# A change to a kernel

A Trainium2 kernel in Tile. Each change is traced through the code before it is run; then its result is given, and at the end why.

## The inputs

From the reference program:

~~~python
D_MODEL = 1024
BATCH = 1
SEQ = 2048
DEPTH = 1
CTX_LEN = 256
GRID_W = 64
ATT_HEADS = 8
ATT_KV_HEADS = 2
ATT_GROUP = ATT_HEADS // ATT_KV_HEADS
ATT_HEAD_DIM = 64
ATT_WIDTH = ATT_HEADS * ATT_HEAD_DIM
ATT_KV_WIDTH = ATT_KV_HEADS * ATT_HEAD_DIM
AXIS_DIM = ATT_HEAD_DIM // 2
ROPE_THETA = 10000.0
Q_BLOCK = 128
HG_HEADS = 4
HG_HEAD_DIM = 128
HG_WIDTH = HG_HEADS * HG_HEAD_DIM
MIX_WIDTH = ATT_WIDTH + HG_WIDTH
CHUNK = 64
D_FF = ((8 * D_MODEL // 3 + 255) // 256) * 256
EPS = 1e-6
IN_SIZES = (ATT_WIDTH, ATT_KV_WIDTH, ATT_KV_WIDTH, HG_WIDTH, HG_WIDTH, HG_WIDTH, HG_WIDTH, HG_WIDTH)
IN_COLS = sum(IN_SIZES)
IN_SPLIT_IDX = tuple(int(v) for v in np.cumsum(IN_SIZES)[:-1])
kernel_name = "hymba_gqa_hgrn2_prefix_dit_block"
_drawn_inputs = setup_inputs
def setup_inputs(seed: int = 0) -> dict:
    key = jax.random.key(seed)
    ks = jax.random.split(key, 17)
    nrm = lambda k, shape, s: jax.random.normal(k, shape, jnp.float32) * s
    return {
        "x": nrm(ks[0], (BATCH, SEQ, D_MODEL), 1.0),
        "c": nrm(ks[1], (BATCH, D_MODEL), 1.0),
        "ctx": nrm(ks[2], (BATCH, CTX_LEN, D_MODEL), 1.0),
        "c_ctx": nrm(ks[3], (D_MODEL,), 1.0),
        "w_mod": nrm(ks[4], (DEPTH, D_MODEL, 6 * D_MODEL), 0.5 * D_MODEL ** -0.5),
        "b_mod": nrm(ks[5], (DEPTH, 6 * D_MODEL), 0.02),
        "g_norm1": 1.0 + nrm(ks[6], (DEPTH, D_MODEL), 0.02),
        "w_in": nrm(ks[7], (DEPTH, D_MODEL, IN_COLS), D_MODEL ** -0.5),
        "g_q": 1.0 + nrm(ks[8], (DEPTH, ATT_HEAD_DIM), 0.02),
        "g_k": 1.0 + nrm(ks[9], (DEPTH, ATT_HEAD_DIM), 0.02),
        "lb_raw": nrm(ks[10], (DEPTH + 1, 2, HG_WIDTH), 0.5),
        "g_hg": 1.0 + nrm(ks[11], (DEPTH, HG_HEAD_DIM), 0.02),
        "w_out": nrm(ks[12], (DEPTH, MIX_WIDTH, D_MODEL), MIX_WIDTH ** -0.5),
        "g_norm2": 1.0 + nrm(ks[13], (DEPTH, D_MODEL), 0.02),
        "w_gu": nrm(ks[14], (DEPTH, D_MODEL, 2 * D_FF), D_MODEL ** -0.5),
        "w_down": nrm(ks[15], (DEPTH, D_FF, D_MODEL), D_FF ** -0.5),
        "g_final": 1.0 + nrm(ks[16], (D_MODEL,), 0.02),
    }
def setup_inputs(seed=0):
    import zlib
    import numpy as np
    out = dict(_drawn_inputs(seed))
    spreads = {}
    factors = {'ctx': 8.0,
     'c_ctx': 7.014,
     'g_norm1': 8.0,
     'g_q': 8.0,
     'g_k': 8.0,
     'lb_raw': 8.0,
     'g_hg': 8.0,
     'g_norm2': 8.0,
     'g_final': 2.861}
    for name, (base, spread) in spreads.items():
        noise = np.random.default_rng([zlib.crc32(name.encode()), seed]).standard_normal(out[name].shape)
        drawn = base * np.exp(spread * noise) if base else spread * noise
        out[name] = __import__('jax').numpy.asarray(drawn.astype(out[name].dtype))
    for name, factor in factors.items():
        out[name] = (out[name] * factor).astype(out[name].dtype)
    return out
~~~

## The kernel

This version passes the check below. Parts that the changes do not touch are left out, as marked.

~~~python
from contextlib import ExitStack
import numpy as np
import concourse.bass as bass
import concourse.tile as tile
from concourse import mybir
from concourse._compat import with_exitstack
F32 = mybir.dt.float32
F32R = mybir.dt.float32r
I32 = mybir.dt.int32
AF = mybir.ActivationFunctionType
ALU = mybir.AluOpType
AX = mybir.AxisListType
P = 128
D = 1024
KT = D // P
T = 2048
NC_TOK = 256
NTOK = T + NC_TOK
DFF = 2816
NFF = DFF // P
# ... lines 21 to 27 left out
SP = 1
# ... lines 29 to 41 left out
LEFT = ("A11", "A12", "A22", "S1", "S2", "S3", "S4")
RIGHT = ("T1", "T2", "T3", "T4")
# ... lines 44 to 53 left out
def block_kernel(ctx: ExitStack, tc: tile.TileContext, a: dict, out: bass.AP, dbg=None):
    nc = tc.nc
    PSUM = bass.MemoryType.PSUM
    f32v = lambda t: t.bitcast(F32)
    def pool(stack, name, bufs=1, space=None, side=None):
        kw = dict(name=name, bufs=bufs, reuse_waits="tile", side=side)
        if space is not None:
            kw["space"] = space
        return stack.enter_context(tc.tile_pool(**kw))
# ... lines 63 to 79 left out
    NHF = NFF // 2
    s_hid = [{n: dram(f"s_hid{j}{n}", [NHF, P, 512]) for n in LEFT} for j in range(2)]
    s_wt = {n: dram(f"s_w{n}", [NHF, P, 512]) for n in RIGHT}
# ... lines 83 to 105 left out
    def columns(sp, ps, name, srcs, dst, tag="rw"):
        n = sum(v.shape[0] for v in srcs)
        rw = sp.tile([P, 512], F32, tag=tag, name=f"rw_{name}", **({"bufs": QE} if tag == "qe" else {}))[:32, :P]
# ... lines 109 to 112 left out
        pt = ps.tile([P, 512], F32, tag="t", name=f"pt_{name}")
        nc.tensor.transpose(pt[:, :n], rw[:n], ident[:n, :n])
        nc.vector.tensor_copy(dst, pt[:, :n])
    with ExitStack() as st:
# ... lines 117 to 126 left out
        columns(sm, ps_t, "b", [a["b_mod"][0, :2 * D].rearrange("(k p) -> k p", p=P)], bcol)
# ... lines 128 to 160 left out
        lr = sm.tile([P, 2, 8], F32, name="lr", bufs=1)
        columns(sm, ps_t, "lb", [a["lb_raw"][l].rearrange("d (h p) -> (d h) p", p=P) for l in range(2)],
                lr.rearrange("p a k -> p (a k)"))
        lm = sm.tile([P, 8], F32, name="lm", bufs=1)
        nc.vector.tensor_tensor(lm, lr[:, 0, :], lr[:, 1, :], op=ALU.max)
        for l in range(2):
            nc.vector.tensor_tensor(lr[:, l, :], lr[:, l, :], lm, op=ALU.subtract)
        nc.scalar.activation(lr, lr, AF.Exp)
        nc.vector.tensor_tensor(lm, lr[:, 0, :], lr[:, 1, :], op=ALU.add)
        nc.vector.reciprocal(lm, lm)
        for l in range(2):
            nc.vector.tensor_tensor(lbc[:, l, :], lr[:, l, :], lm, op=ALU.mult)
    with ExitStack() as st:
        pool(st, "rowpad", side="right").tile([P, 96], F32, name="rowpad")
        wst_p = pool(st, "wst", 1, side="right")
        w_pools = [pool(st, "wA", 1), pool(st, "wB", 1, side="right")]
# ... lines 177 to 183 left out
        xp = ExitStack()
        xpp = pool(xp, "xp", 4, side="right")
        xp2 = pool(xp, "xp2", 1, side="right")
        ps_mm = pool(st, "ps_mm", 4, PSUM)
        nchunk = [0]
        def load_w(pieces):
# ... lines 190 to 193 left out
            for c0, n in pieces:
                nc.sync.dma_start(ws[:, :, o:o + n],
                                  a["w_in"][0, :, c0:c0 + n].rearrange("(k p) c -> p k c", p=P))
# ... lines 197 to 210 left out
        with ExitStack() as p1:
            ps_x = pool(p1, "ps_x", 4, PSUM)
            xh = pool(p1, "xh", 2)
            for gr in list(range(1, NTOK // 256)) + [0]:
                if gr == 0:
                    xp.close()
                    hTc = pool(st, "hTc", side="right")
                    hT[0] = [hTc.tile([P, KT, 256], F32R, name=f"hT{w}0") for w in "hl"]
                    xp2 = pool(p1, "xp3", 2, side="right")
# ... lines 220 to 223 left out
                for j in range(2):
                    xt = (xpp if gr else xp2).tile([P, D], F32, tag="xt", name=f"xt{gr}_{j}")
                    nc.sync.dma_start(xt, src[j * P:(j + 1) * P, :])
                    if gr:
                        jk = xp2.tile([P, D], F32, tag="jk", name=f"jk{gr}_{j}")
# ... lines 229 to 232 left out
                    rs = rstd_from(sm, ss, D, 1, f"x{gr}_{j}")
# ... lines 234 to 240 left out
                for kk in range(KT // 2):
                    pt = ps_x.tile([P, 512], F32, tag="t", name=f"xT{gr}_{kk}")
                    for i in range(2):
                        for j, xt in enumerate(xs):
                            k = 2 * kk + i
                            nc.tensor.transpose(pt[:, i * 256 + j * P:i * 256 + (j + 1) * P],
                                                xt[:, k * P:(k + 1) * P], ident)
                    hh = xh.tile([P, 512], F32, tag="h", name=f"h{gr}_{kk}")
                    for i in range(2):
                        k = 2 * kk + i
                        cs = slice(i * 256, (i + 1) * 256)
                        if kk == 1:
                            nc.scalar.activation(hh[:, cs], pt[:, cs], AF.Identity,
                                                 scale=modc[:, mo, k:k + 1], bias=modc[:, mo + 1, k:k + 1])
                        else:
                            nc.vector.tensor_scalar(hh[:, cs], pt[:, cs], modc[:, mo, k:k + 1],
# ... lines 257 to 262 left out
        evF = pool(st, "evF", 1, side="right")
        qp = pool(st, "qp", 1, side="right")
# ... lines 265 to 291 left out
        def mm_cols(pm, w, b, c0):
            n = sizes[b]
            for k in range(KT):
                for i, (wi, hi) in enumerate(((0, 0), (0, 1), (1, 0))):
                    nc.tensor.matmul(pm[:, :n], w[wi][:, k, c0:c0 + P], hT[b][hi][:, k, :],
                                     start=(k == 0 and i == 0), stop=(k == KT - 1 and i == 2))
        def mm_rows(pm, w, b, j):
            for k in range(KT):
                for i, (wi, hi) in enumerate(((0, 0), (1, 0), (0, 1))):
# ... lines 301 to 313 left out
        def jobs_f(h, w):
            t0 = 0
            for b, n in enumerate(sizes):
# ... lines 317 to 328 left out
        def tiles_of(ctx_too):
            t = 0
            for b, n in enumerate(sizes):
# ... lines 332 to 371 left out
        def qk_side(t, c):
# ... lines 373 to 409 left out
            if isq:
# ... lines 411 to 415 left out
                pt = ps_q.tile([P, 512], F32R, tag="pq", name=f"p{name}")
                for i in range(4):
                    half, pr = i // 2, i % 2
                    o = (1 - half) * n + pr * P
                    nc.tensor.transpose(pt[:, i * P:(i + 1) * P], sk[:, o:o + P], identr)
                nc.scalar.activation(sk, f32v(pt), AF.Copy)
# ... lines 422 to 425 left out
            else:
# ... lines 427 to 432 left out
                pt = ps_q.tile([P, 512], F32R, tag="pq", name=f"p{name}")
                for g in range(2):
                    nc.tensor.transpose(pt[:, g * P:(g + 1) * P], sk[:, g].rearrange("p a d -> p (a d)"),
                                        identr)
                nc.scalar.activation(sf[:, :256], f32v(pt[:, :256]), AF.Copy)
# ... lines 438 to 440 left out
        def first_maxima():
            k0, kq = (w_pools[(len(steps) - 2) % 2].tile([P, KT, 256], F32R, tag=t, name=f"early{t}")
# ... lines 443 to 474 left out
        side = []
# ... lines 476 to 478 left out
        def pump(n):
            if mqueue and next(mqueue[0], 0) == 0:
                mqueue.pop(0)
            since[0] += 1
            if side and len(active) < n and since[0] >= SP:
                active.append(side.pop(0))
                since[0] = 0
            for gen in list(active):
                if next(gen, 0) == 0:
                    active.remove(gen)
        ones_of = lambda c0: [(c0, 256)]
        steps = [None, None,
# ... lines 491 to 493 left out
        steps += [(jobs_f, h, [(C_FF + h * P, P), (C_FB + h * P, P)]) for h in range(NH)]
        steps += [(jobs_i, c, ones_of(C_I + c * 256)) for c in range(2)]
        mods = list(range(8, 24))
        kv, hq = jobs_kv(0, first[0]), jobs_hq(0, first[1])
        for b in range(4):
            for gen, n in ((kv, 4 if b < 3 else 6), (hq, 2)):
                if b == 3 and gen is hq:
                    next(kv, 0)
                    w = load_w(steps[2][2])
                for _ in range(n):
                    next(gen)
        next(hq, 0)
        side += [qk_side(t, None) for t in range(NTOK // P)]
        order = ExitStack()
        order.enter_context(tc.manual_schedule(engines={mybir.EngineType.PE}))
        for i in range(2, len(steps)):
            f, c, _ = steps[i]
            wn = None
            if i in (3, 4):
                side += [qk_side(t + 2, c0) for t in range(NCH) for c0 in (i - 3,)]
# ... lines 514 to 516 left out
            if i == len(steps) - 2:
# ... lines 518 to 522 left out
            if i == len(steps) - 1:
                early = first_maxima()
            for n, _ in enumerate(f(c, w)):
                if i == len(steps) - 1 and n > 2:
                    next(early, 0)
                if n == 1 and i + 1 < len(steps):
                    wn = load_w(steps[i + 1][2])
# ... lines 530 to 534 left out
        while side or active or mqueue:
            pump(PUMP)
        order.close()
    with ExitStack() as st:
        kvp = pool(st, "kvp", 1, side="right")
        qpl = pool(st, "qpl", 1, side="right")
        sm = pool(st, "sma", 3, side="right")
        pp = pool(st, "pp", 6, side="right")
        op = pool(st, "op", 1, side="right")
        ps_st = pool(st, "ps_st", 3, PSUM, side="right")
        ps_av = pool(st, "ps_av", 1, PSUM, side="right")
        hst = ExitStack()
# ... lines 547 to 554 left out
        class Unit:
# ... lines 556 to 562 left out
            def load(self):
                h, u, n = self.h, self.u, self.n
                self.F = up.tile([P, 512, 2], F32, tag="F", name=f"F{h}{u}", bufs=1)
                nc.sync.dma_start(self.F[:, :n, :].rearrange("p t d -> p (t d)"),
                                  s_f[h][:, self.t0 * 2:(self.t0 + n) * 2])
                if u:
                    self.q = up.tile([P, 512], F32, tag="q", name=f"q{h}{u}", bufs=1)
                    nc.sync.dma_start(self.q, s_hq[h][:, (u - 1) * 512:u * 512])
            def prepare(self):
                h, u, n, F = self.h, self.u, self.n, self.F
                M = up.tile([P, 512], F32, tag="M", name=f"M{h}{u}_0", bufs=4)
                C = up.tile([P, 512], F32, tag="C", name=f"C{h}{u}_0", bufs=4)
                pair = "p (j s) -> p j s"
                nc.scalar.activation(M[:, :n].rearrange(pair, s=2), strided(F[:], 0, [[4, n // 2], [3, 2]]),
                                     AF.Identity, scale=-1.0, bias=1.0)
                nc.scalar.activation(C[:, :n].rearrange(pair, s=2), strided(F[:], 1, [[4, n // 2], [1, 2]]),
                                     AF.Identity, scale=-1.0, bias=1.0)
                self.M, self.C, self.T = M, C, F
                if u:
                    self.A = kp.tile([P, 512], F32, tag="A", name=f"A{h}{u}", bufs=6)
                    self.Q = kp.tile([P, 2, 512], F32, tag="Q", name=f"Q{h}{u}", bufs=6)
                    self.kk = up.tile([P, 512], F32, tag="o", name=f"kk{h}{u}", bufs=2)
                    nc.gpsimd.tensor_tensor(self.kk, M, C, op=ALU.add)
                    for d in range(2):
                        getattr(nc, QI).tensor_tensor(self.Q[:, 1 - d, :], self.q, F[:, :, d], op=ALU.mult)
            def diagonal(self):
# ... lines 589 to 592 left out
                nc.scalar.activation(self.A, pa, AF.Copy)
# ... lines 594 to 604 left out
            def level(self, pa=None):
                h, u, n, lv, M, C, Tt = self.h, self.u, self.n, self.lv, self.M, self.C, self.T
                hs = 1 << lv
                nb = n // hs
                if u:
                    nc.vector.copy_predicated(
                        self.A.rearrange("p (c i t) -> p c i t", i=2, t=64),
# ... lines 612 to 614 left out
                C2 = up.tile([P, 512], F32, tag="C", name=f"C{h}{u}_{lv + 1}", bufs=4)
                g4 = nb // 4
                odim = [[4 * hs, g4], [3 * hs, 2], [1, hs]]
                if nb >= 4:
# ... lines 619 to 624 left out
                    nc.scalar.activation(strided(M2[:], hs, cdim), strided(C[:], hs, cdim), AF.Copy)
                    nc.scalar.activation(strided(C2[:], 0, odim), strided(C[:], 0, odim), AF.Copy)
                if u:
                    Q4 = self.Q.rearrange("p d (j s h) -> p d j s h", s=2, h=hs)
                    T3 = Tt[:, :nb, :].rearrange("p (j s) d -> p j s d", s=2)
                    sh = [P, nb // 2, hs]
                    nc.gpsimd.tensor_tensor(Q4[:, 1, :, 1, :], Q4[:, 1, :, 1, :],
                                            T3[:, :, 0, 0][:, :, None].to_broadcast(sh), op=ALU.mult)
                    nc.gpsimd.tensor_tensor(Q4[:, 0, :, 0, :], Q4[:, 0, :, 0, :],
                                            T3[:, :, 1, 1][:, :, None].to_broadcast(sh), op=ALU.mult)
                T2 = up.tile([P, nb // 2, 2], F32, tag=f"T{lv}", name=f"T{h}{u}_{lv}",
                             bufs=8 if lv == 6 else 2)
                nc.vector.tensor_reduce(T2, Tt[:, :nb, :].rearrange("p (j s) d -> p j d s", s=2),
                                        axis=AX.X, op=ALU.mult)
                self.M, self.C, self.T = M2, C2, T2
                self.lv += 1
            def keys(self, d):
                h, u = self.h, self.u
                pk = ps_h.tile([P, 512], F32, tag="h", name=f"pk{h}{u}{d}")
                for c in range(self.nch):
                    src = (self.M, self.C)[(c + d) % 2]
# ... lines 646 to 668 left out
        class Readout:
# ... lines 670 to 686 left out
            def output(self, u):
                h, A, Q = self.h, self.units[u].A, self.units[u].Q
                po = self.po = ps_h.tile([P, 512], F32, tag="h", name=f"po{h}{u}")
                for c in range(3, -1, -1):
                    g = (u - 1) * 4 + c
                    cs = slice(c * P, (c + 1) * P)
                    nc.tensor.matmul(po[:, cs], A[:, cs], self.V[:, g + 2, :], start=True, stop=False)
                    nc.tensor.matmul(po[:, cs], Q[:, 1, cs], self.S[:, g + 2, :], start=False, stop=False)
                    nc.tensor.matmul(po[:, cs], Q[:, 0, cs], self.states.pop(g), start=False, stop=True)
# ... lines 696 to 710 left out
        class Recurrence:
            def __init__(self):
                self.lanes, self.made, self.ctx = {}, {}, {}
                self.V, self.S, self.heads = {}, {}, {}
                self.starts = {1 + 7 * (n // 2) + 3 * (n % 2): n for n in range(4 * NH)}
                self.beside, self.late = iter(()), None
                self.plan = {}
                for n in range(4 * NH):
                    r, h = 8 + 7 * (n // 2) + 3 * (n % 2), n // 4
                    self.at(r, 0, self.close, n, 0)
                    self.at(r, 1, self.close, n, 1)
# ... lines 722 to 728 left out
                    else:
                        self.at(r, 2, self.forward, n)
                        self.at(r, 4, self.readout, h)
                        steps = [(self.chain, 4), (self.output, 4), (self.chain, 3), (self.output, 3),
# ... lines 733 to 735 left out
                        for (f, u), (d, j) in zip(steps, places):
                            self.at(r + d, j, f, h, u)
            def at(self, r, j, f, *args):
                assert (r, j) not in self.plan
                self.plan[r, j] = f, args
# ... lines 741 to 744 left out
            def context(self, h):
                c = self.ctx[h] = Unit(h, 0)
                c.load()
# ... lines 748 to 753 left out
            def close(self, n, d):
                self.made[n].keys(d)
# ... lines 756 to 760 left out
            def forward(self, n):
                self.made[n].forward(self.V[n // 4], self.S[n // 4])
            def readout(self, h):
                self.heads[h] = Readout(h, self.V[h], self.S[h],
                                        {u: self.made[4 * h + u - 1] for u in range(1, 5)}, self.ctx[h])
# ... lines 766 to 771 left out
            def begin(self, r):
                n = self.starts.get(r)
                if n is not None:
                    self.lanes[n % 2] = self.made[n]
# ... lines 776 to 778 left out
                if n is not None:
                    self.made[n] = Unit(n // 4, n % 4 + 1)
                    self.made[n].load()
# ... lines 782 to 784 left out
            def step(self, r, j):
                if self.late is not None and (r, j) in self.plan:
                    self.flush()
                if (r, j) in self.plan:
                    f, args = self.plan.pop((r, j))
                    f(*args)
                if r in self.starts:
                    u = self.made[self.starts[r]]
# ... lines 793 to 816 left out
        class Item:
            def __init__(self, n, qt, g):
                self.n, self.qt, self.g = n, qt, g
                self.nm = f"{qt}_{g}"
                self.pairs, self.sums, self.av = {}, {}, None
            def load(self):
                self.qa = qpl.tile([P, 512], F32R, tag="qa", name=f"qa{self.nm}", bufs=3)
                src = s_q[self.g][self.qt]
                for dup in range(2):
                    nc.sync.dma_start(f32v(self.qa[dup * 64:(dup + 1) * 64, :]),
                                      src[0].rearrange("d h x -> d (h x)"))
# ... lines 828 to 830 left out
            def chunk(self, c):
                if c == 0:
                    self.mn = sm.tile([P, 4, 5], F32, tag="mn", name=f"mn{self.nm}")
                s = ps_mx.tile([P, 512], F32, tag="x", name=f"mx{self.nm}_{c}")
# ... lines 835 to 847 left out
                if c == 17:
                    self.neg = sm.tile([P, 4], F32, tag="neg", name=f"neg{self.nm}")
                    nc.vector.tensor_reduce(self.neg, self.mn, axis=AX.X, op=ALU.min)
            def maxima(self):
                pm = ps_h.tile([P, 512], F32, tag="h", name=f"pn{self.nm}")
                nc.tensor.transpose(pm[:4, :P], self.neg, ident)
                mr = sm.tile([4, P], F32R, tag="mr", name=f"mr{self.nm}", bufs=2)
# ... lines 855 to 857 left out
            def scores(self, k):
                nm = f"{self.nm}_{k}"
                p = k // 2
                if k % 2 == 0:
                    self.pairs[p] = pp.tile([P, 1024], F32, tag="p", name=f"p{self.nm}_{p}")
                s = ps_st.tile([P, 512], F32, tag="s", name=f"s{nm}")
# ... lines 864 to 871 left out
            def add(self, p):
                t = self.sums[p // 3] = op.tile([P, 1024], F32, tag="ps", name=f"ps{self.nm}_{p}")
                nc.gpsimd.tensor_tensor(t, self.pairs[p - 1], self.pairs[p], op=ALU.add)
            def products(self, k0):
                if k0 == 0:
                    self.av = ps_av.tile([P, 512], F32, tag="av", name=f"av{self.nm}")
# ... lines 878 to 885 left out
                for n, t in enumerate((self.sums.pop(b), self.pairs[3 * b + 2])):
# ... lines 887 to 891 left out
            def drain(self):
                self.ot = op.tile([P, 256], F32, tag="ot", name=f"ot{self.nm}")
                nc.scalar.activation(self.ot, self.av[:, :256], AF.Copy)
                self.li = op.tile([P, P], F32, tag="li", name=f"li{self.nm}")
                nc.vector.reciprocal(self.li, self.av[:, 256:384])
            def finish(self, ps, tag):
                pb = ps.tile([P, 512], F32, tag=tag, name=f"pb{self.nm}")
                for e in range(2):
                    nc.tensor.matmul(pb[:, e * P:(e + 1) * P], pick[:, e, :], self.li, start=True, stop=True)
                oo = op.tile([P, 256], F32, tag="oo", name=f"oo{self.nm}")
# ... lines 902 to 924 left out
        chunks, loads = {}, {}
# ... lines 926 to 931 left out
        border = ExitStack()
        border.enter_context(tc.manual_schedule(engines={mybir.EngineType.SP, mybir.EngineType.PE, mybir.EngineType.DVE}))
        items[0].load()
        nc.sync.dma_start(f32v(KS[0]), s_k[0])
        items[1].load()
# ... lines 937 to 943 left out
        for x in range(-6, 0):
            for n, c in chunks.pop(x):
# ... lines 946 to 948 left out
        outputs = {k for k, (f, _) in rec.plan.items() if f == rec.output}
        for x in range(NKT * NIT + 1):
            n, k = divmod(x, NKT)
            item = items[n] if n < NIT else None
            if item is None:
                rec.begin(2 * NIT)
                assert not chunks and not rec.lanes and not rec.plan and rec.late is None
# ... lines 956 to 958 left out
                border.close()
                hst.close()
                p5 = ctx.enter_context(ExitStack())
                ep = pool(p5, "ep", 3)
                wop = pool(p5, "wop")
                wo = [[wop.tile([P, D], F32R, name=f"wo{w}{k}") for w in "hl"] for k in range(KT)]
                gate1 = wop.tile([P, D], F32, name="gate1")
# ... lines 966 to 969 left out
                for k in range(KT):
                    ws = wsp.tile([P, D], F32, tag="ws", name=f"wos{k}")
# ... lines 972 to 975 left out
                nc.sync.dma_start(gate1, rows_bcast(modrow[0, 2 * D:3 * D]))
                mixed = {}
                def mix_token(t):
                    rw = slice(t * P, (t + 1) * P)
                    mx = mp.tile([P, D], F32, tag="mix", name=f"mix{t}")
# ... lines 981 to 987 left out
                    pt = ps_mt.tile([P, 512], F32, tag="t", name=f"mt{t}")
                    for i in range(4):
                        nc.tensor.transpose(pt[:, i * P:(i + 1) * P], mx[:, 512 + i * P:512 + (i + 1) * P], ident)
                    for kk, (src, eng) in enumerate(((mx[:, :512], nc.gpsimd), (pt, nc.vector))):
# ... lines 992 to 1004 left out
            if x == NKT:
                border.close()
                border.enter_context(tc.manual_schedule(engines={mybir.EngineType.PE, mybir.EngineType.DVE}))
            if k == 6 and n + 2 < NIT:
                items[n + 2].load()
# ... lines 1010 to 1014 left out
            for m, c in chunks.pop(x, ()):
# ... lines 1016 to 1020 left out
            made = iter(())
            for hr, j in STEPS.get(k, ()):
# ... lines 1023 to 1028 left out
                if j != 5:
                    next(rec.beside, 0)
                else:
                    made = rec.round()
# ... lines 1033 to 1036 left out
            pending.append(made)
            if k % BATCH == LAGT - 1:
                made = [m for m in pending]
                pending.clear()
                for m in made:
                    next(m, 0)
# ... lines 1043 to 1045 left out
                for m in made:
                    next(m, 0)
    with ExitStack() as st:
        sm = pool(st, "smf", 4, side="right")
        pool(st, "padf", side="right").tile([P, 32], F32, name="padf")
        vA = pool(st, "vA", 8 * KT // 2, side="right")
        tmp = pool(st, "tmp", 10, side="right")
        ps0 = pool(st, "ps0", 4, PSUM, "right")
        t512 = lambda n: tmp.tile([P, 512], F32, tag="x", name=n)
        KH = KT // 2
        raw, V = {}, {}
        serial = [0]
        def slot(pl, dt=F32R):
            serial[0] += 1
            return pl.tile([P, 512], dt, tag="x", name=f"x{serial[0]}")
        def parts(name, src, eng, ph, pl):
            hi, lo = slot(ph), slot(pl)
# ... lines 1063 to 1067 left out
        def project_token(t):
            rw = slice(t * P, (t + 1) * P)
            mh, ml = mixed.pop(t)
            xn = [t512(f"xn{t}{hf}") for hf in range(2)]
            x1 = mp.tile([P, D], F32, tag="x1", name=f"x1_{t}")
# ... lines 1073 to 1076 left out
            for hf in range(2):
                cs = slice(hf * 512, (hf + 1) * 512)
                py = ps_y.tile([P, 512], F32, tag="y", name=f"y{t}_{hf}")
                for k in range(KT):
                    for i, (m, w) in enumerate(((mh, wo[k][0]), (mh, wo[k][1]), (ml, wo[k][0]))):
# ... lines 1082 to 1086 left out
                if hf == 0 and (t + 1) % NCH != NCH // 2:
                    mix_token((t + 1) % NCH)
            nc.sync.dma_start(s_x1[rw, :], x1)
            s1 = sm.tile([P, 1], F32, tag="ss", name=f"ss1_{t}")
            nc.vector.tensor_tensor(s1, ss[:, 0:1], ss[:, 1:2], op=ALU.add)
            rs = rstd_from(sm, s1, D, 1, f"x2_{t}")
            for hf in range(2):
                nc.vector.tensor_scalar(xn[hf], x1[:, hf * 512:(hf + 1) * 512], rs, None, op0=ALU.mult)
            return xn
        def normed_block(blk, xns):
            tb = blk % 2
            for k in range(KT):
                pt = ps0.tile([P, 512], F32, tag="b", name=f"nt{blk}_{k}")
                for j in range(4):
# ... lines 1101 to 1107 stand in the diff
                    nc.vector.tensor_scalar(x, pt, modc[:, 4, k:k + 1], modc[:, 5, k:k + 1],
                                            op0=ALU.mult, op1=ALU.add)
                if blk < 2:
                    nc.sync.dma_start(s_h2[blk][:, k, :], x)
                else:
                    raw[r, tb, kr] = x
                if blk == 2:
                    parts(("B11", "B21")[r], x, nc.vector if k % 2 else nc.gpsimd, vA, vA)
                if k % 2:
                    yield
        def early_sums():
            for (r, tb), (r0, tb0), (r1, tb1) in (((0, 0), (0, 1), (0, 0)), ((0, 1), (1, 1), (0, 1))):
                for k in range(KH):
                    nc.vector.tensor_tensor(raw[r, tb, k], raw[r0, tb0, k], raw[r1, tb1, k], op=ALU.subtract)
                yield
        before = iter(())
        early = iter(())
        for blk in (2, 3, 0, 1):
            xns = []
            for j in range(4):
                xns.append(project_token(blk * 4 + j))
                if j < 2:
                    next(before, 0)
                    next(before, 0)
                else:
                    next(early, 0)
            before = normed_block(blk, xns)
            if blk == 3:
                early = early_sums()
        p5.close()
        wraw = pool(st, "wraw", 2, side="right")
        vB = pool(st, "vB", 6 * KH, side="right")
        ps1 = pool(st, "ps1", 4, PSUM, "right")
        bank = lambda n, p: p.tile([P, 512], F32, tag="b", name=n)
        def build(pair):
            def diff(x, y):
                t = t512(f"d{serial[0]}_{len(V)}")
                nc.vector.tensor_tensor(t, x, y, op=ALU.subtract)
                return t
            if pair == 0:
                V.clear()
                for tb in range(2):
                    for k in range(KT):
                        x = raw[k // KH, tb, k % KH] = slot(vA, F32)
                        nc.sync.dma_start(x, s_h2[tb][:, k, :])
                    yield
                for r, n in enumerate(("B11", "B21")):
                    for k in range(KH):
                        parts(n, raw[r, 0, k], nc.vector, vA, vA)
                    yield
                for _ in early_sums():
                    yield
            T1 = [raw.pop((0, 0, k)) for k in range(KH)]
            for t in T1:
                parts("T1", t, nc.gpsimd if pair else nc.vector, vB, vB)
            yield
            T2 = T1
            for k, t in enumerate(T1):
                nc.vector.tensor_tensor(t, raw[1, 1, k], t, op=ALU.subtract)
            for t in T2:
                parts("T2", t, nc.vector, vB, vB)
            yield
            for k in range(KH):
                parts("B22", raw.pop((1, 1, k)), nc.gpsimd if pair else nc.vector, vB, vB)
            yield
            T4 = [diff(raw.pop((1, 0, k)), T2.pop(0)) for k in range(KH)]
            for k in range(KH):
                parts("T3", raw.pop((0, 1, k)), nc.vector, vA, vA)
            yield
# ... lines 1177 to 1193 stand in the diff
                    def parts(n, src, eng):
                        hi, lo = ((wva if n in ("A11", "A12") else wvb).tile([P, H, P], F32R, tag="v", name=f"{n}{x}{nm}")
                                  for x in "hl")
                        nc.scalar.activation(hi, src, AF.Copy)
                        eng.tensor_tensor(lo, src, f32v(hi), op=ALU.subtract)
                        out[n] = hi, lo
                    def total(n, x, y, op):
                        t = wsum.tile([P, H, P], F32, tag="s", name=f"{n}{nm}")
                        nc.gpsimd.tensor_tensor(t, x, y, op=op)
                        return t
                    parts("A11", a11, nc.vector)
                    parts("A12", a12, nc.vector)
                    yield out
                    s1 = total("S1", a21, a22, ALU.add)
                    parts("S1", s1, nc.gpsimd)
                    s2 = total("S2", s1, a11, ALU.subtract)
                    parts("S2", s2, nc.vector)
                    s4 = total("S4", a12, s2, ALU.subtract)
                    parts("S4", s4, nc.vector)
                    s3 = total("S3", a11, a21, ALU.subtract)
                    parts("S3", s3, nc.gpsimd)
                    parts("A22", a22, nc.gpsimd)
                    yield out
                def product(acc, w, x, start, stop):
                    for k in range(KH):
                        for i, (wi, xi) in enumerate(((0, 0), (0, 1), (1, 0))):
                            nc.tensor.matmul(acc, w[wi][:, k, :], x[xi][k],
                                             start=(start and k == 0 and i == 0),
# ... lines 1222 to 1227 stand in the diff
                    product(A, W["A11"], V["B11"], True, False)
                    r0 = t512(f"r0{pair}_{ff}")
                    nc.scalar.activation(r0, A, AF.Copy)
# ... lines 1231 to 1239 stand in the diff
                    nm = f"{pair}_{ff}"
                    ws, W, A, r0 = nxt
# ... lines 1242 to 1253 stand in the diff
                    r4 = t512(f"r4{nm}")
# ... lines 1255 to 1268 stand in the diff
                    if n + 1 < NFF:
# ... lines 1270 to 1275 stand in the diff
                        store("A22", j, r1)
                        (a11, a21), (a12, a22) = h[0], h[1]
                        s3, s2, s4 = (t512(f"s{i}{nm}") for i in "324")
                        nc.gpsimd.tensor_tensor(s3, a11, a21, op=ALU.subtract)
                        store("S3", j, s3)
                        nc.gpsimd.tensor_tensor(a21, a21, a22, op=ALU.add)
                        store("S1", j, a21)
                        nc.gpsimd.tensor_tensor(s2, a21, a11, op=ALU.subtract)
                        store("S2", j, s2)
                        nc.gpsimd.tensor_tensor(s4, a12, s2, op=ALU.subtract)
                        store("S4", j, s4)
                        h = {}
                        next(side, 0)
        quadrant = lambda r, c, j: a["w_down"][0, (r * NHF + j) * P:(r * NHF + j + 1) * P, c * 512:(c + 1) * 512]
        def right_sums():
            for j in range(NHF):
                b = {}
                for r in range(2):
                    for c in range(2):
                        t = b[r, c] = tmp.tile([P, 512], F32, tag="x", name=f"wq{j}{r}{c}")
                        nc.sync.dma_start(t, quadrant(r, c, j))
                nc.vector.tensor_tensor(b[0, 0], b[0, 1], b[0, 0], op=ALU.subtract)
                nc.sync.dma_start(s_wt["T1"][j], b[0, 0])
                nc.vector.tensor_tensor(b[0, 1], b[1, 1], b[0, 1], op=ALU.subtract)
                nc.sync.dma_start(s_wt["T3"][j], b[0, 1])
                nc.vector.tensor_tensor(b[1, 1], b[1, 1], b[0, 0], op=ALU.subtract)
                nc.sync.dma_start(s_wt["T2"][j], b[1, 1])
# ... lines 1303 to 1309 stand in the diff
                dwb = pool(d2, "dwb", 4)
                y1p = pool(d2, "y1p", 4)
# ... lines 1312 to 1336 stand in the diff
                        hi, lo = (slot(vA) if pair == 0 else
                                  (dwa, dwb)[i % 2].tile([P, 512], F32R, tag="p", name=f"{x}{pair}_{i}{f}")
                                  for x in ("dh", "dl"))
                        nc.scalar.activation(hi, src, AF.Copy)
                        nc.vector.tensor_tensor(lo, src, f32v(hi), op=ALU.subtract)
                        ready[i].append((hi, lo))
                ys, sss = {}, {}
                row = lambda tb, t: slice(((pair * 2 + tb) * 4 + t) * P, ((pair * 2 + tb) * 4 + t + 1) * P)
                def rows(tb, t):
                    y = ys[tb, t] = (y0p, y1p)[tb].tile([P, D], F32, tag="y", name=f"y{pair}{tb}{t}")
                    nc.sync.dma_start(y, s_x1[row(tb, t), :])
                def square(tb, cb, t):
                    cs = slice(cb * 512, (cb + 1) * 512)
                    if (tb, t) not in sss:
                        sss[tb, t] = sm.tile([P, 2], F32, tag="ssd", name=f"ssf{pair}{tb}{t}", bufs=8)
                    x = t512(f"sq{pair}{tb}{cb}{t}")
                    nc.scalar.activation(x, ys[tb, t][:, cs], AF.Square, accum_out=sss[tb, t][:, cb:cb + 1])
                def norm(tb, t):
                    s1 = sm.tile([P, 1], F32, tag="ss", name=f"ss1f{pair}{tb}{t}")
                    nc.vector.tensor_tensor(s1, sss[tb, t][:, 0:1], sss[tb, t][:, 1:2], op=ALU.add)
                    return rstd_from(sm, s1, D, 1, f"xf{pair}{tb}{t}")
                def emptied(n, acc, t):
                    tb, cb = plan[n][5]
                    last = n == len(plan) - 1
                    cs = slice(cb * 512, (cb + 1) * 512)
                    y = ys[tb, t]
                    x = t512(f"yg{pair}{n}{t}")
# ... lines 1364 to 1378 left out
                                                       op0=ALU.mult, op1=ALU.mult)
                        nc.scalar.activation(y[:, 512:], y[:, 512:], AF.Copy, scale=rs)
                        nc.sync.dma_start(out[0, row(1, t), :], y)
                def mms(i, t):
                    n, j = steps[i]
                    start, stop = plan[n][3:5]
                    (lh, ll), (rh, rl) = ready[i]
                    for f, (l, r) in enumerate(((lh, rh), (lh, rl), (ll, rh))):
# ... lines 1387 to 1394 stand in the diff
                for i, (n, j) in enumerate(steps):
                    bk, start = plan[n][2:4]
# ... lines 1397 to 1404 stand in the diff
                        rows((i - 2) // 4, (i - 2) % 4)
                    if i == 10:
                        nc.sync.dma_start(gfin, rows_bcast(a["g_final"]))
                    if i < len(steps) - kept:
                        for t in range(4):
                            mms(i, t)
                    if pending:
                        emptied(*pending.pop(0))
                    if j == NHF - 1 and n < len(plan) - 1:
                        pending += [(n, cur[t], t) for t in range(4)]
                    if i >= 4 and i % 6 == 0:
                        next(side, 0)
                for t in range(4):
# ... lines 1418 to 1430 stand in the diff
    col = np.tile(np.arange(64, dtype=np.float32), T // 64)
    ar, ac = row[:, None] * inv, col[:, None] * inv
    ang = np.concatenate([ar, ar, ac, ac], axis=-1).astype(np.float32).astype(np.float64)
    sgn = np.concatenate([-np.ones(16), np.ones(16)] * 2)
    rope = np.stack([np.cos(ang), np.sin(ang) * sgn], axis=1).astype(np.float32)
    i = np.arange(P)
    mask = np.stack(
        [((i[:, None] >> lv) ^ (i[None, :] >> lv)) == 1 for lv in range(7)], axis=1
# ... lines 1439 to 1441 left out
_INS = ["x", "c", "ctx", "c_ctx", "w_mod", "b_mod", "g_norm1", "w_in", "g_q", "g_k", "lb_raw",
        "g_hg", "w_out", "g_norm2", "w_gu", "w_down", "g_final"]
_OUTS = [((1, T, D), "float32")]
def kernel(**inputs):
# ... lines 1446 to 1455 left out
    outs = [nc.dram_tensor(f"out_{i}_dram", s, mybir.dt.from_np(np.dtype(d)), kind="ExternalOutput").ap()
            for i, (s, d) in enumerate(_OUTS)]
# ... lines 1458 to 1461 left out
~~~

## The check

Each version is built for the chip and then run in the instruction-level simulator with its race detector on. The run must end, and the outputs must be finite and agree with the reference within bounds. A version can fail by a data race, a semaphore race, a deadlock, NaN or inf, wrong values, a read of memory that it has not written, or a refusal by the build. The simulator fills memory that was never written with NaN and refuses most reads of bytes that still belong to an earlier tile. Tile gives a tile its slot at its first write; tiles of one tag take their slots in the order in which the code first writes them, while other ready work may be reordered; a deadlock over slots is found when the kernel is built. The race detector takes semaphore waits and drains, with what follows from them, as order. Queue order serves between TensorE's matmuls and transposes, except in the row-tile case below; on another engine it does not order a compute instruction's write after an earlier compute instruction's read, whatever the distance. It also counts as data races, when nothing orders them, two engines on one PSUM bank and 32-partition quadrant, reads included; two matmuls from different row tiles of one tiling mode into one bank and quadrant; and two Pool instructions in which different Q7 cores both read or both write the same 16 partitions, the cores being counted from each operand's start partition. A wait on an engine's compute instruction covers its earlier compute instructions. Most reads of SBUF or PSUM bytes last written under another tensor's name are refused, padding included.

## Change 1, to the kernel above

~~~diff
--- before.py
+++ after.py
@@ -1101,7 +1101,7 @@
                     o = k % 4 * P
                     nc.tensor.transpose(pt[:, j * P:(j + 1) * P], xns[j][k // 4][:, o:o + P], ident)
                 r, kr = divmod(k, KT // 2)
-                x = slot(vA if blk >= 2 else ep if blk == 0 else vB, F32)
+                x = slot(vA if blk >= 2 else ep, F32) if blk != 1 else t512(f"hb{k}")
                 if blk == 1 and k % 2:
                     nc.scalar.activation(x, pt, AF.Identity, scale=modc[:, 4, k:k + 1], bias=modc[:, 5, k:k + 1])
                 else:
@@ -1177,17 +1177,29 @@
             for t in T4:
                 parts("T4", t, nc.gpsimd if pair else nc.vector, vA, vA)
             yield
-        def hidden(pair, side, made):
+        order = [j + half * NHF for j in range(NHF) for half in range(2)]
+        fetched = {}
+        def fetch(pair, ff):
+            gu = fetched[pair, ff] = [wraw.tile([P, KT, P], F32, tag=f"w{ab}", name=f"w{pair}_{ff}{ab}")
+                                      for ab in range(2)]
+            for ab, w in enumerate(gu):
+                c0 = ab * DFF + ff * P
+                nc.sync.dma_start(w, a["w_gu"][0, :, c0:c0 + P].rearrange("(k p) c -> p k c", p=P))
+        SPE = mybir.EngineType.SP
+        loads = ExitStack()
+        def fixed_loads(on):
+            if on:
+                loads.enter_context(tc.manual_schedule(engines={SPE}))
+            else:
+                loads.close()
+        def hidden(pair, side, made, tail):
             with ExitStack() as d1:
                 wva = pool(d1, "wva", 8)
                 wsum = pool(d1, "wsum", 4)
                 wvb = pool(d1, "wvb", 12)
                 def weights(ff):
                     nm = f"{pair}_{ff}"
-                    g, u = (wraw.tile([P, KT, P], F32, tag=f"w{ab}", name=f"w{nm}{ab}") for ab in range(2))
-                    for ab, w in enumerate((g, u)):
-                        c0 = ab * DFF + ff * P
-                        nc.sync.dma_start(w, a["w_gu"][0, :, c0:c0 + P].rearrange("(k p) c -> p k c", p=P))
+                    g, u = fetched.pop((pair, ff))
                     H = KT // 2
                     a11, a12, a21, a22 = g[:, :H], g[:, H:], u[:, :H], u[:, H:]
                     out = {}
@@ -1222,6 +1234,8 @@
                                              stop=(stop and k == KH - 1 and i == 2),
                                              skip_group_check=True)
                 def first(ff):
+                    if (pair, ff) not in fetched:
+                        fetch(pair, ff)
                     ws = weights(ff)
                     W = next(ws)
                     A = bank(f"pA{pair}_{ff}", ps0)
@@ -1231,9 +1245,13 @@
                     return ws, W, A, r0
                 def store(n, j, t):
                     nc.sync.dma_start(s_hid[pair][n][j], t)
-                order = [j + half * NHF for j in range(NHF) for half in range(2)]
+                border = ExitStack()
+                if pair:
+                    border.enter_context(tc.manual_schedule(engines={mybir.EngineType.PE}))
                 with tc.high_priority():
                     nxt = first(order[0])
+                    if (pair, order[1]) not in fetched:
+                        fetch(pair, order[1])
                 h = {}
                 for n, ff in enumerate(order):
                     half, j = divmod(ff, NHF)
@@ -1242,12 +1260,16 @@
                     B, C = (bank(f"p{b}{nm}", ps1) for b in "BC")
                     if n:
                         next(ws)
+                    if n == 2 and not pair:
+                        fixed_loads(False)
+                    if n == NFF - 1 and pair:
+                        fixed_loads(True)
+                    if n == NFF - 1:
+                        tail()
                     product(C, W["A12"], V["B21"], True, True)
                     nc.vector.tensor_tensor(r0, C, r0, op=ALU.add)
                     nc.scalar.activation(r0, r0, AF.Silu)
                     if n == 0:
-                        for _ in before:
-                            pass
                         next(ws)
                         next(made, 0)
                     product(B, W["S1"], V["T1"], True, False)
@@ -1255,14 +1277,17 @@
                     nc.scalar.activation(r4, B, AF.Copy)
                     next(made, 0)
                     product(A, W["S2"], V["T2"], False, False)
+                    next(before, 0)
                     r1 = t512(f"r1{nm}")
                     nc.scalar.activation(r1, A, AF.Copy)
                     next(made, 0)
                     product(B, W["S4"], V["B22"], False, True)
+                    next(before, 0)
                     nc.vector.tensor_tensor(r1, B, r1, op=ALU.add)
                     nc.scalar.activation(r1, r1, AF.Silu)
                     next(made, 0)
                     product(A, W["S3"], V["T3"], False, False)
+                    next(before, 0)
                     nc.vector.tensor_tensor(r4, A, r4, op=ALU.add)
                     nc.gpsimd.tensor_tensor(r1, r1, r4, op=ALU.mult)
                     next(made, 0)
@@ -1270,6 +1295,10 @@
                         nxt = first(order[n + 1])
                     product(A, W["A22"], V["T4"], False, True)
                     nc.vector.tensor_tensor(r0, A, r0, op=ALU.mult)
+                    if n == 0:
+                        for _ in before:
+                            pass
+                        border.close()
                     h[half] = r0, r1
                     store(("A11", "A12")[half], j, r0)
                     if half:
@@ -1303,7 +1332,23 @@
                 nc.vector.tensor_tensor(b[1, 0], b[1, 0], b[1, 1], op=ALU.subtract)
                 nc.sync.dma_start(s_wt["T4"][j], b[1, 0])
                 yield
-        def down(pair, side):
+        AHEAD = 4
+        direct = {"B11": (0, 0), "B21": (1, 0), "B22": (1, 1)}
+        plan = [("A11", "B11", "A", True, False, (0, 0)), ("S1", "T1", "B", True, False, (1, 1)),
+                ("S2", "T2", "A", False, False, (0, 1)), ("S4", "B22", "B", False, True, (0, 1)),
+                ("S3", "T3", "A", False, False, (1, 1)), ("A12", "B21", "C", True, True, (0, 0)),
+                ("A22", "T4", "A", False, True, (1, 0))]
+        steps = [(n, j) for n in range(len(plan)) for j in range(NHF)]
+        raws = {}
+        def load(pair, i):
+            if i >= len(steps):
+                return
+            n, j = steps[i]
+            ln, rn = plan[n][:2]
+            t = raws[pair, i] = wraw.tile([P, D], F32, tag=f"w{i % 2}", name=f"lr{pair}_{i}")
+            nc.sync.dma_start(t[:, :512], s_hid[pair][ln][j])
+            nc.sync.dma_start(t[:, 512:], quadrant(*direct[rn], j) if rn in direct else s_wt[rn][j])
+        def down(pair, side, tail):
             with ExitStack() as d2:
                 y0p = pool(d2, "y0p", 4)
                 dwa = pool(d2, "dwa", 4)
@@ -1312,25 +1357,11 @@
                 rowp = pool(d2, "rowp")
                 gate2 = rowp.tile([P, D], F32, name=f"gate2{pair}")
                 gfin = rowp.tile([P, D], F32, name=f"gfin{pair}")
-                direct = {"B11": (0, 0), "B21": (1, 0), "B22": (1, 1)}
-                plan = [("A11", "B11", "A", True, False, (0, 0)), ("S1", "T1", "B", True, False, (1, 1)),
-                        ("S2", "T2", "A", False, False, (0, 1)), ("S4", "B22", "B", False, True, (0, 1)),
-                        ("S3", "T3", "A", False, False, (1, 1)), ("A12", "B21", "C", True, True, (0, 0)),
-                        ("A22", "T4", "A", False, True, (1, 0))]
-                steps = [(n, j) for n in range(len(plan)) for j in range(NHF)]
-                raws, ready = {}, {}
-                def load(i):
-                    if i >= len(steps):
-                        return
-                    n, j = steps[i]
-                    ln, rn = plan[n][:2]
-                    t = raws[i] = wraw.tile([P, D], F32, tag=f"w{i % 2}", name=f"lr{pair}_{i}")
-                    nc.sync.dma_start(t[:, :512], s_hid[pair][ln][j])
-                    nc.sync.dma_start(t[:, 512:], quadrant(*direct[rn], j) if rn in direct else s_wt[rn][j])
+                ready = {}
                 def exact(i):
                     if i >= len(steps):
                         return
-                    t = raws.pop(i)
+                    t = raws.pop((pair, i))
                     ready[i] = []
                     for f in range(2):
                         src = t[:, f * 512:(f + 1) * 512]
@@ -1387,8 +1418,9 @@
                         nc.tensor.matmul(cur[t], l[:, t * P:(t + 1) * P], r, start=(start and j == 0 and f == 0),
                                          stop=(stop and j == NHF - 1 and f == 2), skip_group_check=True)
                 with tc.high_priority():
-                    for i in range(3):
-                        load(i)
+                    for i in range(AHEAD):
+                        if (pair, i) not in raws:
+                            load(pair, i)
                     exact(0)
                 banks, pending = {}, []
                 kept = 2 if pair else 4
@@ -1397,8 +1429,14 @@
                     if j == 0 and start:
                         banks[bk] = [bank(f"pd{pair}{bk}{t}", ps0 if bk == "A" else ps1) for t in range(4)]
                     cur = banks[bk]
-                    load(i + 3)
                     exact(i + 1)
+                    load(pair, i + AHEAD)
+                    if i == 12 and pair:
+                        fixed_loads(False)
+                    if i == len(steps) - 6 and pair:
+                        fixed_loads(True)
+                    if i == len(steps) - kept:
+                        tail()
                     if i == 0:
                         nc.sync.dma_start(gate2, rows_bcast(modrow[0, 5 * D:6 * D]))
                     if 2 <= i < 10:
@@ -1418,13 +1456,19 @@
                     for i in range(len(steps) - kept, len(steps)):
                         mms(i, t)
                     emptied(len(plan) - 1, cur[t], t)
-        hidden(1, right_sums(), build(1))
+        def loads_down(pair):
+            for i in range(AHEAD):
+                load(pair, i)
+        def loads_hidden():
+            for ff in order[:2]:
+                fetch(0, ff)
+        hidden(1, right_sums(), build(1), lambda: loads_down(1))
         todo = build(0)
-        down(1, todo)
+        down(1, todo, loads_hidden)
         for _ in todo:
             pass
-        hidden(0, iter(()), iter(()))
-        down(0, iter(()))
+        hidden(0, iter(()), iter(()), lambda: None)
+        down(0, iter(()), lambda: None)
 def _constants():
     inv = np.float32(10000.0) ** (-np.arange(0, 32, 2, dtype=np.float32) / np.float32(32))
     row = np.repeat(np.arange(T // 64, dtype=np.float32), 64)
~~~

### Trace

**Step 1. The diff, hunk by hunk.**
- `normed_block`: block 1's staging tile moves from `vB` to `t512(f"hb{k}")`, that is pool `tmp`, tag "x", 10 slots.
- `fetch`, `fetched`, `fixed_loads`: the gate and up weight loads become separate calls on `wraw` tags w0 and w1 (2 slots each), with SP order fixed in stretches.
- `weights`, `first`: they take the fetched pair, and fetch it if it is missing.
- `border`: TensorE order is fixed through trip 0 of `hidden(1)`.
- `hidden` loop: `tail()` runs at n = 21. `for _ in before` at n = 0 moves from ahead of the S1 product to after the A22 product, with one `next(before, 0)` after each of the S2, S4 and S3 products.
- `plan`, `steps`, `raws`, `load` move out of `down`, with keys `(pair, i)` and AHEAD = 4. `exact(i + 1)` now comes before `load(pair, i + AHEAD)`.
- The drivers pass the tails.

**Step 2. Which pool does each `hb` tile use, and is the expression right?** `x = slot(vA if blk >= 2 else ep, F32) if blk != 1 else t512(f"hb{k}")` gives blocks 2 and 3 `vA`, block 0 `ep`, block 1 `tmp`. Block 0's generator receives 2 + 2 calls in the j < 2 turns of block 1. It yields at k = 1, 3, 5, 7, so all eight k are emitted before `p5.close()`. Both `nc.scalar.activation` and `nc.vector.tensor_scalar` may read PSUM and write an fp32 SBUF tile, so the operands are legal. What remains is slot occupancy.

**Step 3. `wraw` in `hidden(1)` and its tail.** Both tile shapes are 1024 fp32, 4096 bytes. At n = 21, `if n: next(ws)` comes before `tail()`, so the code has already emitted the last readers of weights 20 and 21. Loads 0 to 3 take w0, w1, w0, w1, replacing those four tiles. Their sources are `s_hid[1]["A11"][0..3]`, stored at n = 0, 2, 4, 6. The writer of each is therefore earlier in the code.

**Step 4. `wraw` in `down`.** At i = 0, tiles 0 to 3 are loaded, exact 0 has been emitted and exact 1 is emitted; then load 4 (w0) replaces tile 0. At i = 40, load 44 replaces tile 40, whose `exact` was emitted at i = 39. At i = 75, `exact(76)` has been emitted, load 79 returns because there are 77 steps, and the two fetches replace tiles 74, 73, 76, 75. The index `t = raws.pop((pair, i))` matches the writer's key throughout.

**Step 5. SP order.** It is fixed from n = 21 of `hidden(1)` to i = 12 of `down(1)`, and from i = 71 to n = 2 of `hidden(0)`. At i = 6 the side generator loads eight `s_h2[0]` tiles into `vA`. They wait for V tiles of pair 1, whose last products are earlier in the code and need no later SP load. At i = 12 the order is released before `next(side, 0)`. No cycle shows here.

**Step 6. How many `tmp` slots are in use when `hidden(1)` starts?** `xn = [t512(f"xn{t}{hf}") for hf in range(2)]` gives two tiles per token, and `project_token` returns them. Block 1 covers tokens 4 to 7: eight tiles. Their only later readers are `nc.tensor.transpose(pt[:, j * P:(j + 1) * P], xns[j][k // 4][:, o:o + P], ident)`. The hf = 0 tiles are read for k = 0 to 3, the hf = 1 tiles for k = 4 to 7. Block 1's generator has not been advanced when the block loop ends, so all eight are held and 2 of 10 slots are free.

**Step 7. Trip n = 0 of `hidden(1)` by hand, tag "x" of `tmp`.**
- `first(0)`: `r0 = t512(...)`, written by a copy of A. Held: 9.
- C product: r0 updated in place. `next(made, 0)` runs T1's parts into `vB`, no `tmp` tile.
- After the S1 product: `r4 = t512(f"r4{nm}")`, written by a copy of B. Held: 10.
- `next(made, 0)`: T2 in place plus parts into `vB`, no `tmp` tile.
- After the S2 product: the new `next(before, 0)` emits k = 0 and 1, whose first writes are hb0 and hb1. hb0 is the eleventh tile.
- Only then come r1, and the product `nc.gpsimd.tensor_tensor(r1, r1, r4, op=ALU.mult)`.

In the version before, `for _ in before` ran with r0 alone beside the eight xn tiles, and its staging came from `vB`; r4 came afterwards. The side generator `right_sums` first advances when `half` is 1, so it adds nothing here.

**Step 8. Can any of the ten be released before hb0 is written?**
- r0 is read by the closing `nc.vector.tensor_tensor(r0, A, r0, op=ALU.mult)` and by the A11 store. The A accumulation needs the copy of A into r1 before the S3 product overwrites A. r1 is a later tile of the same tag, so its first write comes after hb0 and hb1.
- r4 is last read in the multiplication with r1, so it waits on r1 likewise.
- The hf = 1 xn tiles need the transposes of k = 7.
- The hf = 0 xn tiles need the transposes of k = 3.

**Step 9. Can the transposes of k = 3 run ahead of hb0?** They write `pt`, tag "b" of `ps0`, which has 4 banks. Bank `pA1_0` comes from `bank(f"pA{pair}_{ff}", ps0)` with the same tag and stays held until the A22 product. That leaves three banks, for the pt tiles of k = 0, 1 and 2. The pt of k = 3 needs a fifth. The earliest of the three is freed only when VectorE has read it, and that read is the very instruction writing hb0. The next is read by the write of hb1, then hb2, both later tiles of tag "x". So the cycle is: hb0 waits for a `tmp` slot; the first slot that could come free waits for the transposes of k = 3; those wait for a `ps0` bank; that bank waits for hb0.

**Step 10. Does reordering offer a way out?** Tiles of one tag are first written in code order, so r4 cannot be put behind hb0, nor r1 ahead of it. TensorE order is moreover fixed by `border`. The high-priority block around `first` changes r0's priority, not the tag order. The eight xn tiles precede r0 in the code. The lines left out in `project_token` cannot shorten xn's life, since the transposes read them later. Any further `tmp` tile would only tighten the count.

**Step 11. Weighing.** The `wraw` rotation, the keys and the SP stretches close. The `tmp` count does not: eight xn tiles, r0 and r4 fill ten slots, and hb0 asks for one more, while the four `ps0` banks bar the only way to free one. This holds on every schedule and is met while slots are allocated at build time, before any value is computed. The forecast is a deadlock over slots, found when the kernel is built.

Verdict before the run: it deadlocks (chance of passing: 5 in 100).

### Result

The version deadlocked.

~~~text
DeadlockException: Deadlock detected!
Tile hb0_21658 (needed by I-21659, InstTensorScalarPtr from kernel.py::1108) is waiting for a slot of tag 'x' of pool 'tmp' (bufs=10); all of that tag's slots are held by r01_0_21541, r41_0_21619, xn40_21088, xn41_21089, xn50_21209, xn51_21210, xn60_21330, xn61_21331, xn70_21419, xn71_21420.
Tile nt1_3_21707 (needed by I-21708, InstMatmult from kernel.py::1102) is waiting for a slot of tag 'b' of pool 'ps0' (bufs=4); all of that tag's slots are held by nt1_0_21653, nt1_1_21661, nt1_2_21699, pA1_0_21528.
Tile x72_21738 (needed by I-21740, InstTensorTensor from kernel.py::1064) is waiting for a slot of tag 'x' of pool 'vA' (bufs=32); all of that tag's slots are held by x10_20351, x11_20353, x12_20354, x13_20451, x14_20453, x15_20454, x16_20462, x17_20464, x18_20465, x19_20473, x1_20318, x20_20475, x21_20476, x22_20484, x23_20486, x24_20487, x28_20783, x2_20320, x3_20321, x4_20329, x5_20331, x65_21725, x66_21726, x67_21729, x68_21730, x69_21733, x6_20332, x70_21734, x71_21737, x7_20340, x8_20342, x9_20343.
Tile S1h1_1_22014 (needed by I-22016, InstActivation from kernel.py::1209) is waiting for a slot of tag 'v' of pool 'wvb' (bufs=12); all of that tag's slots are held by A22h1_0_21587, A22h1_11_21867, A22l1_0_21588, A22l1_11_21868, S2h1_11_21851, S2l1_11_21852, S3h1_0_21583, S3h1_11_21863, S3l1_0_21584, S3l1_11_21864, S4h1_11_21857, S4l1_11_21858.
Tile w1_21_22252 (needed by I-22254, InstDMACopy from kernel.py::1187) is waiting for a slot of tag 'w1' of pool 'wraw' (bufs=2); all of that tag's slots are held by w1_11_21942, w1_121_22111.
Tile S11_12_22153 (needed by I-22154, InstTensorTensor from kernel.py::1214) is waiting for a slot of tag 's' of pool 'wsum' (bufs=4); all of that tag's slots are held by S11_1_22012, S21_1_22018, S31_1_22030, S41_1_22024.
[cut]
~~~

## Trying a fix

Step 9 already found this cycle: hb0 waits on ten held `tmp` slots (r01_0, r41_0, eight xn), while nt1_3 waits on the four `ps0` banks nt1_0, nt1_1, nt1_2 and pA1_0. Two `before` calls must precede r4; all four calls then also precede T4's four `diff` tiles.

~~~diff
--- before.py
+++ after.py
@@ -1268,4 +1268,5 @@
                         tail()
                     product(C, W["A12"], V["B21"], True, True)
+                    next(before, 0)
                     nc.vector.tensor_tensor(r0, C, r0, op=ALU.add)
                     nc.scalar.activation(r0, r0, AF.Silu)
@@ -1274,4 +1275,5 @@
                         next(made, 0)
                     product(B, W["S1"], V["T1"], True, False)
+                    next(before, 0)
                     r4 = t512(f"r4{nm}")
                     nc.scalar.activation(r4, B, AF.Copy)
~~~

With r0 and eight xn tiles held, hb0 and hb1 can rotate through the tenth slot as their stores end. The k = 3 transposes then free four xn tiles before r4. At hb6 at most r0, r4, r1 and four xn are held beside staging, and T4's four `diff` tiles come after the last xn reader. Pool sizes do not change. The risk is a later fault in the fixed SP stretches or a left-out line, hidden so far; it looks small. Chance of passing: 84 in 100.

The patched version passed the check.

The run confirms that the two earlier calls clear the deadlock; neither edit was run alone, and the patched version was not run on a chip. The patch cures the fault. It gives up having k = 0 to 3 of block 1 behind the S2 and S4 products. "Two `before` calls must precede r4" is stricter than the listed cycle requires. With one call there, hb0 and hb1 pass through the tenth slot and their reads free the banks of nt1_0 and nt1_1. The transposes of k = 3 then need no write of hb2 and can free four xn tiles after r4 is written. By this count one call breaks the cycle, but only the version with two was run. A staging pool of its own is another place, its space not shown.

## Why change 1 failed

The deciding rule is the check's: a tile gets its slot at its first write, and tiles of one tag are first written in code order. Before the change two things protected these lines: block 1 was staged in `vB`, and `for _ in before` emptied the generator before `r4` and `r1` were asked for. The remaining waits listed likely follow from this one.

On a chip. The build stops while the instructions are being ordered, so no program exists and nothing reaches a chip.

The trace in hindsight. Steps 6 to 9 decided it, and they hold. The result leaves the SP stretches of step 5 and the `wraw` rotation of steps 3 and 4 without a fault of their own: the patched version keeps those lines and passed. Step 10 set aside left-out lines of `project_token` and did not rest on them.

To carry over. When a staging tile moves into a tag shared with longer-lived tiles, or its emission moves later among them, count every tile of that tag still held at its first write, and check whether the readers that would free one need a PSUM bank, or anything else, that only this write can release.
